# A change to a kernel

A Trainium2 kernel in raw Bass for eight cores. Each change is traced through the code before it is run; then its result is given, and at the end why.

## The reference

~~~python
import math
import jax, jax.numpy as jnp
from jax import lax
import numpy as np
D_MODEL = 2048
BATCH = 4
SEQ = 4096
DEPTH = 1
CHUNK = 64
Q_BLOCK = 128
EPS = 1e-6
NEG_INF = -1e30
ROPE_THETA = 10000.0
MLA_HEADS = 8
Q_LORA = 512
KV_LORA = 256
QK_NOPE = 128
QK_ROPE = 64
V_HEAD = 128
MLA_WIDTH = MLA_HEADS * V_HEAD
FOX_HEADS = 8
FOX_HEAD_DIM = 128
FOX_WIDTH = FOX_HEADS * FOX_HEAD_DIM
MIX_WIDTH = MLA_WIDTH + FOX_WIDTH
IN_SPLITS = (Q_LORA, KV_LORA, QK_ROPE, FOX_WIDTH, FOX_WIDTH, FOX_WIDTH, FOX_HEADS)
IN_DIM = sum(IN_SPLITS)
FFN_HIDDEN = ((8 * D_MODEL // 3 + 255) // 256) * 256
kernel_name = "hybrid_mla_fox_parallel_heads"
def rms_norm(x, g):
    xf = x.astype(jnp.float32)
    y = xf * lax.rsqrt(jnp.mean(xf * xf, axis=-1, keepdims=True) + EPS)
    return y.astype(x.dtype) * g
def apply_rope(x, cos, sin):
    half = x.shape[-1] // 2
    x1, x2 = x[..., :half], x[..., half:]
    return jnp.concatenate([x1 * cos - x2 * sin, x2 * cos + x1 * sin], axis=-1)
def block_attention(q, k, v, scale, causal_unit, log_decay=None):
    B, H, S, _ = q.shape
    dv = v.shape[-1]
    n_blocks = S // Q_BLOCK
    key_unit = jnp.arange(S) // causal_unit
    def one_block(i):
        start = i * Q_BLOCK
        q_i = lax.dynamic_slice_in_dim(q, start, Q_BLOCK, axis=2)
        t = start + jnp.arange(Q_BLOCK)
        s = jnp.einsum('bhqd,bhkd->bhqk', q_i, k).astype(jnp.float32) * scale
        if log_decay is not None:
            c_i = lax.dynamic_slice_in_dim(log_decay, start, Q_BLOCK, axis=2)
            s = s + c_i[..., :, None] - log_decay[..., None, :]
        allowed = key_unit[None, :] <= (t // causal_unit)[:, None]
        s = jnp.where(allowed, s, NEG_INF)
        p = jax.nn.softmax(s, axis=-1).astype(v.dtype)
        return jnp.einsum('bhqk,bhkd->bhqd', p, v)
    out = lax.map(one_block, jnp.arange(n_blocks))
    return out.transpose(1, 2, 0, 3, 4).reshape(B, H, S, dv)
def setup_inputs(seed: int = 0) -> dict:
    key = jax.random.key(seed)
    ks = jax.random.split(key, 20)
    def nrm(k, shape, fan_in):
        return jax.random.normal(k, shape, jnp.float32) * fan_in ** -0.5
    def gain(k, shape):
        return 1.0 + 0.02 * jax.random.normal(k, shape, jnp.float32)
    x = jax.random.normal(ks[0], (BATCH, SEQ, D_MODEL), jnp.float32)
    offset = jax.random.randint(ks[1], (BATCH,), 0, 4096, dtype=jnp.int32)
    positions = (jnp.arange(SEQ, dtype=jnp.int32)[None, :] + offset[:, None]).astype(jnp.int32)
    return {
        "x": x,
        "positions": positions,
        "g_attn_norm": gain(ks[2], (DEPTH, D_MODEL)),
        "w_in": nrm(ks[3], (DEPTH, D_MODEL, IN_DIM), D_MODEL),
        "b_forget": jax.random.uniform(ks[4], (DEPTH, FOX_HEADS), jnp.float32, 1.0, 4.0),
        "g_q_lat": gain(ks[5], (DEPTH, Q_LORA)),
        "w_uq": nrm(ks[6], (DEPTH, Q_LORA, MLA_HEADS * (QK_NOPE + QK_ROPE)), Q_LORA),
        "g_kv_lat": gain(ks[7], (DEPTH, KV_LORA)),
        "w_ukv": nrm(ks[8], (DEPTH, KV_LORA, MLA_HEADS * (QK_NOPE + V_HEAD)), KV_LORA),
        "g_out_mla": gain(ks[9], (DEPTH, MLA_WIDTH)),
        "g_out_fox": gain(ks[10], (DEPTH, FOX_WIDTH)),
        "w_out": nrm(ks[11], (DEPTH, MIX_WIDTH, D_MODEL), MIX_WIDTH),
        "g_ffn_norm": gain(ks[12], (DEPTH, D_MODEL)),
        "w_gate": nrm(ks[13], (DEPTH, D_MODEL, FFN_HIDDEN), D_MODEL),
        "w_up": nrm(ks[14], (DEPTH, D_MODEL, FFN_HIDDEN), D_MODEL),
        "w_down": nrm(ks[15], (DEPTH, FFN_HIDDEN, D_MODEL), FFN_HIDDEN),
        "g_final_norm": gain(ks[16], (D_MODEL,)),
    }
def reference(x, positions, g_attn_norm, w_in, b_forget, g_q_lat, w_uq, g_kv_lat,
              w_ukv, g_out_mla, g_out_fox, w_out, g_ffn_norm, w_gate, w_up, w_down,
              g_final_norm):
    B, S, _ = x.shape
    inv_freq = ROPE_THETA ** (-jnp.arange(0, QK_ROPE, 2, dtype=jnp.float32) / QK_ROPE)
    ang = positions.astype(jnp.float32)[..., None] * inv_freq
    cos = jnp.cos(ang)[:, :, None, :].astype(x.dtype)
    sin = jnp.sin(ang)[:, :, None, :].astype(x.dtype)
    split_idx = list(np.cumsum(IN_SPLITS)[:-1])
    for l in range(DEPTH):
        h = rms_norm(x, g_attn_norm[l])
        proj = h @ w_in[l]
        q_lat, kv_lat, k_rope, fq, fk, fv, f_logit = jnp.split(proj, split_idx, axis=-1)
        q = (rms_norm(q_lat, g_q_lat[l]) @ w_uq[l]).reshape(B, S, MLA_HEADS, QK_NOPE + QK_ROPE)
        q_nope, q_pe = q[..., :QK_NOPE], q[..., QK_NOPE:]
        q_pe = apply_rope(q_pe, cos, sin)
        kv = (rms_norm(kv_lat, g_kv_lat[l]) @ w_ukv[l]).reshape(B, S, MLA_HEADS, QK_NOPE + V_HEAD)
        k_nope, v_mla = kv[..., :QK_NOPE], kv[..., QK_NOPE:]
        k_pe = apply_rope(k_rope[:, :, None, :], cos, sin)
        k_pe = jnp.broadcast_to(k_pe, (B, S, MLA_HEADS, QK_ROPE))
        q_mla = jnp.concatenate([q_nope, q_pe], axis=-1).transpose(0, 2, 1, 3)
        k_mla = jnp.concatenate([k_nope, k_pe], axis=-1).transpose(0, 2, 1, 3)
        v_mla = v_mla.transpose(0, 2, 1, 3)
        o_mla = block_attention(q_mla, k_mla, v_mla, 1.0 / math.sqrt(QK_NOPE + QK_ROPE), CHUNK)
        o_mla = o_mla.transpose(0, 2, 1, 3).reshape(B, S, MLA_WIDTH)
        q_fox = fq.reshape(B, S, FOX_HEADS, FOX_HEAD_DIM).transpose(0, 2, 1, 3)
        k_fox = fk.reshape(B, S, FOX_HEADS, FOX_HEAD_DIM).transpose(0, 2, 1, 3)
        v_fox = fv.reshape(B, S, FOX_HEADS, FOX_HEAD_DIM).transpose(0, 2, 1, 3)
        log_f = jax.nn.log_sigmoid(f_logit.astype(jnp.float32) + b_forget[l].astype(jnp.float32))
        c = jnp.cumsum(log_f.transpose(0, 2, 1), axis=-1)
        o_fox = block_attention(q_fox, k_fox, v_fox, 1.0 / math.sqrt(FOX_HEAD_DIM), 1, c)
        o_fox = o_fox.transpose(0, 2, 1, 3).reshape(B, S, FOX_WIDTH)
        mixed = jnp.concatenate([rms_norm(o_mla, g_out_mla[l]), rms_norm(o_fox, g_out_fox[l])], axis=-1)
        x = x + mixed @ w_out[l]
        h2 = rms_norm(x, g_ffn_norm[l])
        x = x + (jax.nn.silu(h2 @ w_gate[l]) * (h2 @ w_up[l])) @ w_down[l]
    return rms_norm(x, g_final_norm)
~~~

## The kernel

This version passes the check below. Parts that the changes do not touch are left out, as marked.

~~~python
import contextlib
import math
import numpy as np
import concourse.bass as bass
import concourse.mybir as mybir
from concourse.bass_utils import run_bass_kernel_spmd
F32 = mybir.dt.float32
BF16 = mybir.dt.bfloat16
I32 = mybir.dt.int32
U8 = mybir.dt.uint8
AF = mybir.ActivationFunctionType
ALU = mybir.AluOpType
AX = mybir.AxisListType
D = 2048
S = 4096
NB = 32
NO = 16
FF = 5632
NCH = FF // 128
EPS = 1e-6
QSCALE = 1.0 / math.sqrt(192.0)
FSCALE = 1.0 / math.sqrt(128.0)
# ... lines 23 to 28 stand in the diff
    def __init__(self, eng, fn, dma_sem):
        self.eng = eng
        self.fn = fn
        self.deps = []
        self.needed = False
# ... lines 34 to 37 left out
class Prog:
# ... lines 39 to 45 left out
    def op(self, eng, fn, reads=(), writes=(), dma_sem=None):
        o = Op(eng, fn, dma_sem)
        deps = []
        for b in list(reads) + list(writes):
            if b not in self.state:
                self.state[b] = [list(self.inherit.get(_base(b), [])), []]
        for b in reads:
            deps.extend(self.state[b][0])
            if _base(b) == "ps":
                deps.extend(r for r in self.state[b][1] if r.eng != eng)
        for b in writes:
            st = self.state[b]
            deps.extend(st[0])
            deps.extend(st[1])
        seen = set()
        for d in deps:
            if id(d) in seen or d is o:
                continue
# ... lines 64 to 70 stand in the diff
        for b in reads:
            rl = self.state[b][1]
            if dma_sem is None:
                for i_ in range(len(rl)):
                    if rl[i_].eng == eng and rl[i_].dma_sem is None:
                        del rl[i_]
                        break
            rl.append(o)
        for b in writes:
            self.state[b] = [[o], []]
        tag = ("d", dma_sem) if dma_sem is not None else ("e", eng)
        for b in list(reads) + list(writes):
            self.touch.setdefault(_base(b), {})[tag] = o
        if dma_sem is not None:
            self.last_dma[dma_sem] = o
        self.ops[eng].append(o)
        return o
    def emit(self):
        nc = self.nc
        sem_names = set()
        for e in ENGS:
            for o in self.ops[e]:
                if o.dma_sem is not None:
                    sem_names.add("d_" + o.dma_sem)
        sem_names = sorted(sem_names)
        all_names = ["e_" + e for e in ENGS] + sem_names
        with contextlib.ExitStack() as st:
            sems = {n: st.enter_context(nc.semaphore(n)) for n in all_names}
            cnt = {n: 0 for n in all_names}
            for e in ENGS:
                for o in self.ops[e]:
                    if o.dma_sem is not None:
                        n = "d_" + o.dma_sem
# ... lines 104 to 109 left out
            blk = st.enter_context(nc.Block())
            def run(engobj, e):
                waited = {}
                for o in self.ops[e]:
# ... lines 114 to 118 left out
                    for n, v in need.items():
                        if waited.get(n, 0) >= v:
# ... lines 121 to 124 left out
                    if o.dma_sem is not None:
# ... lines 126 to 140 left out
        self.P = P
# ... lines 142 to 155 left out
        off = self.top
# ... lines 157 to 163 left out
        self.P.inherit[name] = inh
# ... lines 165 to 171 left out
    def at(self, name, shape, dt, off):
        self.uid += 1
        name = "%s#%d" % (name, self.uid)
        n = 1
        for s in shape:
            n *= s
        size = n * _DTSZ[dt]
        assert off % 64 == 0 and off + size <= ARENA_BYTES, (name, off, size)
        inh = []
        for (nm, o, s) in self.dead + self.live:
            if o < off + size and off < o + s:
                inh.extend(self.P.touch.get(nm, {}).values())
        self.P.inherit[name] = inh
        self.dead.append((name, off, size))
        v = self.a[:, off:off + size].bitcast(dt)
        if len(shape) == 2:
            v = v.rearrange("p (a b) -> p a b", a=shape[0])
        elif len(shape) == 3:
            v = v.rearrange("p (a b c) -> p a b c", a=shape[0], b=shape[1])
        return name, v
# ... lines 192 to 198 left out
def build_program():
# ... lines 200 to 226 left out
    tri_d = din("c_tri", [128, 128])
    ones_d = din("c_ones", [128, 128])
# ... lines 229 to 233 left out
    def scratch(name, shape, dt=BF16):
        return nc.dram_tensor(name, list(shape), dt, kind="Internal").ap()
    KTM = scratch("s_ktm", [8, 128, S])
    KTF = scratch("s_ktf", [8, 128, S])
    VM = scratch("s_vm", [S, 1024])
    VF = scratch("s_vf", [S, 1024])
    QTN = scratch("s_qtn", [8, 128, S // 2])
    QTP = scratch("s_qtp", [8, 64, S // 2])
    QTF = scratch("s_qtf", [8, 128, S // 2])
# ... lines 243 to 249 stand in the diff
    H2S = scratch("s_h2", [8, 128, 16, 128])
    with contextlib.ExitStack() as es:
        arena_t = es.enter_context(nc.sbuf_tensor("arena", [128, ARENA_BYTES], U8))
        ps_all = es.enter_context(nc.psum_tensor("bank", [128, 4096], F32))[:]
        banks = [ps_all[:, i * 512:(i + 1) * 512] for i in range(8)]
        P = Prog(nc)
        A = Arena(P, arena_t[:])
        BK = [("ps", i) for i in range(8)]
        def bf_bank(i):
            return banks[i][:].bitcast(BF16).rearrange("p (a b) -> p a b", a=8)
        def dma(q, out, in_, reads, writes, sem):
            return P.op(q, lambda e: e.dma_start(out=out, in_=in_), reads=reads, writes=writes, dma_sem=sem)
        def mm(out, lhsT, rhs, start, stop, reads, writes):
            return P.op("pe", lambda e: e.matmul(out, lhsT=lhsT, rhs=rhs, start=start, stop=stop), reads=reads, writes=writes)
        def tr(out, in_, reads, writes):
            return P.op("pe", lambda e: e.transpose(out=out, in_=in_, identity=identb), reads=list(reads) + [k_identb], writes=writes)
        def act(out, in_, func, reads, writes, bias=None, scale=None, accum=None):
            kw = {}
            if bias is not None:
                kw["bias"] = bias
            if scale is not None:
                kw["scale"] = scale
            if accum is not None:
                kw["accum_out"] = accum
            return P.op("act", lambda e: e.activation(out=out, in_=in_, func=func, **kw), reads=reads, writes=writes)
        def amul(out, in_, c, reads, writes):
            return P.op("act", lambda e: e.mul(out=out, in_=in_, mul=c), reads=reads, writes=writes)
        def tcopy(eng, out, in_, reads, writes):
            if eng == "act":
                return P.op("act", lambda e: e.copy(out=out, in_=in_), reads=reads, writes=writes)
            return P.op(eng, lambda e: e.tensor_copy(out=out, in_=in_), reads=reads, writes=writes)
        def tt(eng, out, in0, in1, op, reads, writes):
            return P.op(eng, lambda e: e.tensor_tensor(out=out, in0=in0, in1=in1, op=op), reads=reads, writes=writes)
# ... lines 283 to 288 left out
        def memset(eng, ap, val, writes):
            return P.op(eng, lambda e: e.memset(ap, val), writes=writes)
# ... lines 291 to 294 left out
        k_identf, identf = A.alloc("identf", [128], F32)
# ... lines 296 to 329 left out
        NT = 8
# ... lines 331 to 358 left out
        for ri, (tl, kt) in enumerate(((cosT, k_cos), (sinT, k_sin), (t1, k_t1))):
            for q in range(4):
                dma("act", ROPE[ri][:, q * 1024:(q + 1) * 1024], tl[q * 32:(q + 1) * 32, :], [kt], [("ROPE", ri, q)], "rope")
        rope_keys = [("ROPE", ri, q) for ri in range(3) for q in range(4)]
# ... lines 363 to 374 left out
        off_xs = A.live[-1][1]
        k_sq, sq = A.alloc("sq", [2, 4, 512], BF16)
        off_sq = A.live[-1][1]
# ... lines 378 to 384 left out
        k_cs, cs = A.alloc("cs", [512], F32)
# ... lines 386 to 396 left out
        def nbank():
            b = bkc_[0] % 7
            bkc_[0] += 1
            return b
# ... lines 401 to 555 left out
        for blk in range(1, 4):
# ... lines 557 to 561 left out
        q0 = [lambda: st0.__setitem__("ql", u_ql(0)), lambda: u_Q(0, 0), lambda: u_qln(0, st0["ql"])]
# ... lines 563 to 569 left out
        o_ = off_kl
# ... lines 571 to 576 left out
        kKT, KTb, kV, Vb = [], [], [], []
        for sl in range(2):
            k_, t_ = A.at("KT%d" % sl, [S], BF16, o_ + 57344 + sl * 20608)
            kKT.append(k_)
            KTb.append(t_)
            k_, t_ = A.at("V%d" % sl, [NB, 130], BF16, o_ + 65536 + sl * 20608)
# ... lines 583 to 593 left out
        for sl in range(2):
            memset("dve", Vb[sl][:, :, 128:130], 1.0, [(kV[sl], "ones")])
        o_ = off_h1
        k_bg, biasg = A.at("biasg", [4, NB, 8], F32, o_)
        k_wr, wrel = A.at("wrel", [NO, 8], F32, o_ + 4096)
        k_negc, negc = A.at("negc", [NB, 8], F32, o_ + 4608)
        k_maskF, maskF = A.at("maskF", [2, 2, 128], BF16, o_ + 5632)
        k_maskM, maskM = A.at("maskM", [2, 2, 128], F32, o_ + 7680)
        k_osb, osb = A.at("osb", [2, 4, 129], F32, o_ + 9728)
        k_rcb, rcb = A.at("rcb", [2, 4], F32, o_ + 13888)
        k_of, of32 = A.at("of32", [512], F32, o_ + 14336)
        o_ = off_xs
        k_trif, trif = A.at("trif", [128], F32, o_)
        k_onesf, onesf = A.at("onesf", [128], F32, o_ + 512)
        k_z, z = A.at("z", [NB, 8], F32, o_ + 1024)
        k_l, lpos = A.at("lpos", [NB, 8], F32, o_ + 2048)
        k_tb, tbc = A.at("tbc", [NB, 8], F32, o_ + 3072)
# ... lines 611 to 620 stand in the diff
        tt("dve", z, flog, bfg.unsqueeze(1).broadcast_to([128, NB, 8]), ALU.add, flog_keys + [k_bfg], [k_z])
        ts("dve", z, z, -80.0, None, ALU.max, None, [k_z], [k_z])
        act(lpos, z, AF.Exp, [k_z], [k_l], scale=-1.0)
        act(lpos, lpos, AF.Ln, [k_l, k_oneb], [k_l], bias=oneb, scale=1.0)
# ... lines 625 to 630 left out
        def c_chain1():
# ... lines 632 to 639 left out
            for a in range(1, NO):
                tt("dve", Sx[:, a, :], Sx[:, a - 1, :], psum_[:, a - 1, :], ALU.add, [(k_Sx, a - 1), k_ps], [(k_Sx, a)])
            sxk = [(k_Sx, a) for a in range(NO)]
            for o, view, oview in ((0, own_v, oth_v), (1, oth_v, own_v)):
                dv = g4(dlt[:, o, :].unsqueeze(2).broadcast_to([128, NO, 8]))
                tt("dve", view(pre), oview(tbc), dv, ALU.mult, [k_tb, k_dlt], [(k_pre, o)])
                tt("dve", view(pre), view(pre), g4(Sx), ALU.add, [(k_pre, o)] + sxk, [(k_pre, o)])
# ... lines 647 to 661 stand in the diff
        for f in lu[8:]:
# ... lines 663 to 669 stand in the diff
        k_PT, PT = A.at("PT", [8, 512], BF16, o_ + 36864)
        k_sq2, osq = A.at("osq", [512], F32, o_ + 45056)
        k_obf, obf = A.at("obf", [2, 4, 128], BF16, o_ + 47104)
# ... lines 673 to 680 stand in the diff
        k_kpeT, kpeT = A.at("kpeT", [S], BF16, o_ + 17408)
        QTs = ((k_Q0, QT0), (k_Q1, QT1))
        dma("sp", gout, g_out.partition_broadcast(128), [], [k_gout], "c12")
# ... lines 684 to 689 stand in the diff
        def head_loads(q, hi):
            if hi >= 16:
                return
            hh = HORD[hi]
            fox = hh >= 8
            h = hh % 8
            sl = hi % 2
            sx = q[0]
            kq, QT = QTs[sl]
            KTsrc, Vsrc, Qsrc = (KTF, VF_v, QTF) if fox else (KTM, VM_v, QTN)
            ktag, vtag, qtag = ("KTF", "VF", "QTF") if fox else ("KTM", "VM", "QTN")
            for i in range(4):
# ... lines 702 to 711 stand in the diff
        head_loads("pool", 1)
# ... lines 713 to 721 stand in the diff
            r = s2c[0] % 4
            s2c[0] += 1
# ... lines 724 to 733 stand in the diff
                mm(banks[b][:, 0:512], wuqp[:, k, o + c * 128:o + (c + 1) * 128], qnt[:, g, k], k == 0, k == 3, [k_wuqp, (k_qnt, g)], [BK[b]])
            dst, kd = ((qa, k_qa), (qb, k_qb))[half]
            stt("dve", dst, banks[b][:, 0:512], QSCALE, cq[:, half], ALU.mult, ALU.mult, [BK[b]] + [(k_cq, half, i) for i in range(4)], [kd])
            if half == 1:
                r = sslot()
                tt("dve", stg[:, r], qa, qb, ALU.add, [k_qa, k_qb], [(k_stg, r)])
                dma("sp", QTP_f[c * 128:(c + 1) * 128, g * 512:(g + 1) * 512], stg[:, r], [(k_stg, r)], [("QTP", c, g)], "stg%d" % r)
        def m_qn(g, h):
# ... lines 742 to 746 left out
            dma("sp", QTN[h][:, g * 512:(g + 1) * 512], stg[:, r], [(k_stg, r)], [("QTN", h, g)], "stg%d" % r)
        def m_kn(t, h):
            b = fbank()
            for k in range(2):
                mm(banks[b][:, 0:512], wkn[:, k, h * 128:(h + 1) * 128], kvn[:, t, k], k == 0, k == 1, [k_wkn, (k_kvn, t)], [BK[b]])
            r = sslot()
            tcopy("dve", stg[:, r], banks[b][:, 0:512], [BK[b]], [(k_stg, r)])
# ... lines 754 to 804 stand in the diff
            return [(k_PT, u["pslot"] + j) for j in range(len(u["tys"]))]
        def t_qk(u):
            sl = u["hi"] % 2
            fox = u["hh"] >= 8
            kq, QT = QTs[sl]
            W = 512 - 128 * u["i"]
            q0 = u["g"] * 512 + 128 * u["i"]
            for j, ty in enumerate(u["tys"]):
                n = blk_n(u["m"], ty)
# ... lines 814 to 819 stand in the diff
                       [k_kpeT, (k_kpeT, "z"), (k_QP, sl), (k_QP, sl, "z")], [BK[b]])
# ... lines 821 to 873 stand in the diff
            P.op("dve", lambda e, o=rcb[:, gs].unsqueeze(2), i_=osb[:, gs, :, 128:129]: e.reciprocal(out=o, in_=i_), reads=ok, writes=[(k_rcb, gs)])
            tt("dve", of3, osb[:, gs, :, 0:128], rcb[:, gs].unsqueeze(2).broadcast_to([128, 4, 128]), ALU.mult, ok + [(k_rcb, gs)], [k_of])
            tt("dve", obf[:, gs], of3, gout[:, hh * 128:(hh + 1) * 128].unsqueeze(1).broadcast_to([128, 4, 128]), ALU.mult, [k_of, k_gout], [(k_obf, gs)])
            tt("dve", osq, of32, of32, ALU.mult, [k_of], [k_sq2])
# ... lines 878 to 905 stand in the diff
        def pre_wo():
            for ct in range(4):
                k_, t_ = A.at("wo%d" % ct, [16, 512], BF16, off_kl + ct * 16384 if ct < 3 else off_fk)
                k_wo.append(k_)
                wo.append(t_)
                for q in range(4):
                    dma("pool", t_[:, q * 4:(q + 1) * 4, :], w_out_v[:, q * 4:(q + 1) * 4, ct * 512:(ct + 1) * 512], [], [(k_, q)], ("wkl%d" % q, "wvf%d" % q, "wfk%d" % q, "wfk%d" % (4 + q))[ct])
            for r in range(3):
                k_, t_ = A.at("xr%d" % r, [D], F32, (off_xs, off_xs + 8192, off_sq + 8192)[r])
# ... lines 915 to 921 left out
        def ot_load(gi):
            g = GORD[gi]
            sl = gi % 2
            if gi < 2:
                k_, t_ = A.at("OTg%d" % sl, [16, 512], BF16, off_kl + 57344 + sl * 20608)
                k_OTg.append(k_)
                OTg.append(t_)
            for i in range(2):
                dma("pool", OTg[sl][:, i * 8:(i + 1) * 8, :], OTS_v[:, i * 8:(i + 1) * 8, g * 512:(g + 1) * 512],
                    [("OTS", c, g) for c in range(i * 8, (i + 1) * 8)], [(k_OTg[sl], i)], "OTg%d_%d" % (sl, i))
        gcount = [0]
# ... lines 933 to 953 stand in the diff
                    fi += 1
            if step == nfox - 9:
                while fi < len(filler):
                    filler[fi][1]()
# ... lines 958 to 964 stand in the diff
        ot_load(1)
        A.release(p1_mark)
        A.release(attn_mark)
        k_ssum, ssum = A.alloc("ssum", [4, 8], F32)
        k_ss2, ss2 = A.alloc("ss2", [NO], F32)
        k_rs2, rs2 = A.alloc("rs2", [NO], F32)
        k_ss3, ss3 = A.alloc("ss3", [NO], F32)
# ... lines 972 to 978 left out
        for o in (off_h1, off_h1 + 4096, off_h1 + 8192, off_h1 + 12288, off_kl + 73856, off_sq + 25600):
            k_, t_ = A.at("wgu", [16, 128], BF16, o)
# ... lines 981 to 985 left out
        def gu_load(c):
            for j, wv in enumerate((w_gate_v, w_up_v)):
                sl = 2 * (c % 3) + j
# ... lines 989 to 1006 left out
        def norm2(bi):
            r, s_ = bi % 3, bi % 2
            xk = [(k_xr[r], ct) for ct in range(4)]
# ... lines 1010 to 1015 left out
        def norm2_tr(bi):
            s_ = bi % 2
            for half in range(2):
                tb = 6 + half
                bv = bf_bank(tb)
# ... lines 1021 to 1030 left out
        for bi in range(NO):
            if bi % 4 == 0:
                g = GORD[bi // 4]
                P.op("dve", lambda e, o=ssum[:, g], i_=ssq_att[:, 4 * g:4 * g + 4].rearrange("p a (q h) -> p (a q) h", q=2): e.tensor_reduce(out=o, in_=i_, axis=AX.X, op=ALU.add),
                     reads=[(k_ssa, g, hh) for hh in range(16)], writes=[(k_ssum, g)])
# ... lines 1036 to 1046 left out
        k_x1, x1 = A.at("x1", [8, D], F32, off_kl)
# ... lines 1048 to 1057 left out
        def ffn_unit(tg, c, tt_):
            sl = 2 * (c % 3)
# ... lines 1060 to 1069 left out
        def down(cs_, i):
            for ct in range(4):
                bk = 6 + dcnt[0] % 2
                dcnt[0] += 1
                for ci, c in enumerate(cs_):
                    ga = (c // 4) % 2
                    mm(banks[bk], aT[:, ga, c % 4, i * 128:(i + 1) * 128], wd[:, c % 8, ct * 512:(ct + 1) * 512], ci == 0, ci == len(cs_) - 1,
                       [(k_aT, ga, c % 4, i // 4), (k_wd, c % 8)], [BK[bk]])
                xs_ = x1[:, i, ct * 512:(ct + 1) * 512]
# ... lines 1079 to 1088 stand in the diff
            for i in range(8):
                dma("sp", x1[:, i, :], X1S[tg * 8 + i], [("X1S", tg * 8 + i)], [(k_x1, i, ct) for ct in range(4)], "xo%d" % i)
        x1_load(0)
        for tg in range(2):
            c0 = tg * NCH
            for g in range(NG):
                for cg in range(4):
# ... lines 1096 to 1101 left out
                    if c == 0:
                        norm2_tr(NO - 1)
                        dma("sp", gfin, g_fin.partition_broadcast(128), [], [k_gfin], "c14")
                if 1 <= g < NG - 1:
                    for i in range(8):
                        down(range(c0 + 4 * g - 4, c0 + 4 * g), i)
            if tg == 0:
                for i in range(8):
                    dma("sp", h2T[:, :, i * 128:(i + 1) * 128], H2S[i], [("H2S", i)], [(k_h2T, i, 0), (k_h2T, i, 1)], "h2l%d" % i)
# ... lines 1111 to 1116 stand in the diff
def own_blocks(par):
    r = []
    for j in range(8):
        r += [4 * j, 4 * j + 3] if par == 0 else [4 * j + 1, 4 * j + 2]
    return r
def key_order(par):
# ... lines 1123 to 1127 left out
def _consts(par):
    ob, tb = own_blocks(par), own_blocks(1 - par)
    p = np.arange(128)
    maskM = np.zeros((128, 2, 2, 128), np.float32)
# ... lines 1132 to 1137 left out
        for ty in range(2):
# ... lines 1139 to 1187 left out
        b, par = c // 2, c % 2
        ob, ko = own_blocks(par), key_order(par)
# ... lines 1190 to 1202 left out
        b, par = c // 2, c % 2
        out[b].reshape(NB, 128, D)[own_blocks(par)] = res.results[c]["out"].reshape(NO, 128, D)
    return out
~~~

## The check

Each version is built for the chip and then run in the instruction-level simulator with its race detector on. The run must end, and the outputs must be finite and agree with the reference within bounds. A version can fail by a data race, a semaphore race, a deadlock, NaN or inf, wrong values, a read of memory that it has not written, or a refusal by the build. The simulator fills memory that was never written with NaN and refuses most reads of bytes that still belong to an earlier tile.

## Change 1, to the kernel above

~~~diff
--- before.py
+++ after.py
@@ -23,6 +23,7 @@
 PI = float(np.pi)
 NEG = -1.0e30
 ARENA_BYTES = 211968
+GROUPED = ("c", "ca", "c2", "c3", "cs", "cq0", "cq1", "pos", "rope", "cb", "cl0", "cl1", "cr0", "cr1", "x0a")
 ENGS = ("pe", "act", "dve", "pool", "sp")
 class Op:
     __slots__ = ("eng", "fn", "deps", "needed", "count", "dma_sem")
@@ -64,7 +65,7 @@
             seen.add(id(d))
             if d.eng == "pe" and eng == "pe" and d.dma_sem is None and dma_sem is None:
                 continue
-            if d.dma_sem is not None:
+            if d.dma_sem is not None and d.dma_sem in GROUPED:
                 d = self.last_dma[d.dma_sem]
             d.needed = True
             o.deps.append(d)
@@ -243,7 +244,7 @@
     OTS = scratch("s_ots", [16, 128, S // 2])
     KPE = scratch("s_kpe", [64, S])
     ROPE = scratch("s_rope", [3, 32, S], F32)
-    CB = scratch("s_cb", [128, 128], F32)
+    CB = scratch("s_cb", [3, 8, NB, 128])
     KVN = scratch("s_kvn", [8, 128, 2, 512])
     QNT = scratch("s_qnt", [4, 128, 4, 512])
     X1S = scratch("s_x1", [NO, 128, D], F32)
@@ -611,10 +612,12 @@
         k_pre, pre = A.at("pre", [NB, 8], F32, o_ + 4096)
         k_ps, psum_ = A.at("pairs", [NO, 8], F32, o_ + 5120)
         k_Sx, Sx = A.at("Sx", [NO, 8], F32, o_ + 5632)
-        k_rel, rel = A.at("rel", [8, NO], F32, o_ + 6144)
-        k_relT, relT = A.at("relT", [128], F32, o_ + 6656)
-        dma("sp", trif, tri_d, [], [k_trif], "c2")
-        dma("sp", onesf, ones_d, [], [k_onesf], "c2")
+        k_dg, dg = A.at("dg", [8, NB], F32, o_ + 6144)
+        k_dgT, dgT = A.at("dgT", [2, 128], F32, o_ + 7168)
+        k_dr, dr = A.at("dr", [2, 128], F32, o_ + 8192)
+        k_dp, dp = A.at("dp", [3, 2, 128], BF16, o_ + 9216)
+        dma("pool", trif, tri_d, [], [k_trif], "c2")
+        dma("pool", onesf, ones_d, [], [k_onesf], "c2")
         dma("pool", maskF, maskF_d.rearrange("p (a b c) -> p a b c", a=2, b=2), [], [k_maskF], "c4")
         dma("sp", maskM, maskM_d.rearrange("p (a b c) -> p a b c", a=2, b=2), [], [k_maskM], "c3")
         flog_keys = [(k_flog, n) for n in range(NB)]
@@ -647,15 +650,24 @@
             tt("dve", negc, negc, pre, ALU.add, [k_negc, (k_pre, 0), (k_pre, 1)], [k_negc])
             for g in range(4):
                 tt("dve", biasg[:, g], negc, Sx[:, 4 * g:4 * g + 1, :].broadcast_to([128, NB, 8]), ALU.subtract, [k_negc] + sxk, [(k_bg, g)])
-                tt("dve", rel[:, :, 4 * g:4 * g + 4], Sx[:, 4 * g:4 * g + 1, :].broadcast_to([128, 4, 8]).rearrange("p i h -> p h i"),
-                   negc[:, 8 * g:8 * g + 4, :].rearrange("p i h -> p h i"), ALU.subtract, [k_negc] + sxk, [(k_rel, g)])
-            act(wrel.rearrange("p a h -> p h a"), rel, AF.Exp, [(k_rel, g) for g in range(4)], [k_wr])
+                tt("dve", dg[:, :, 8 * g:8 * g + 8], negc[:, 8 * g:8 * g + 8, :].rearrange("p i h -> p h i"),
+                   Sx[:, 4 * g:4 * g + 1, :].broadcast_to([128, 8, 8]).rearrange("p i h -> p h i"), ALU.subtract, [k_negc] + sxk, [(k_dg, g)])
+            act(wrel.rearrange("p (g i) h -> p g h i", g=4), dg.rearrange("p h (g o i) -> p g h o i", g=4, o=2)[:, :, :, 0], AF.Exp, [(k_dg, g) for g in range(4)], [k_wr], scale=-1.0)
         def c_chain2():
-            b = nbank()
-            P.op("pe", lambda e: e.transpose(out=banks[b][:, 0:128], in_=rel.rearrange("p h a -> p (h a)"), identity=identf),
-                 reads=[(k_rel, g) for g in range(4)] + [k_identf], writes=[BK[b]])
-            tcopy("dve", relT, banks[b][:, 0:128], [BK[b]], [k_relT])
-            dma("sp", CB, relT, [k_relT], ["CB"], "cb")
+            for j in range(2):
+                b = nbank()
+                P.op("pe", lambda e, b=b, j=j: e.transpose(out=banks[b][:, 0:128], in_=dg[:, 4 * j:4 * j + 4].rearrange("p h n -> p (h n)"), identity=identf),
+                     reads=[(k_dg, g) for g in range(4)] + [k_identf], writes=[BK[b]])
+                tcopy("dve", dgT[:, j], banks[b][:, 0:128], [BK[b]], [(k_dgT, j)])
+            dk = [(k_dgT, 0), (k_dgT, 1)]
+            tcopy("dve", dp[:, 0], dgT, dk, [(k_dp, 0)])
+            tt("dve", dr, dgT, dp[:, 0], ALU.subtract, dk + [(k_dp, 0)], [k_dr])
+            tcopy("dve", dp[:, 1], dr, [k_dr], [(k_dp, 1)])
+            tt("dve", dr, dr, dp[:, 1], ALU.subtract, [k_dr, (k_dp, 1)], [k_dr])
+            tcopy("dve", dp[:, 2], dr, [k_dr], [(k_dp, 2)])
+            for part in range(3):
+                for j in range(2):
+                    dma("sp", CB[part][4 * j:4 * j + 4].rearrange("h n t -> (h n) t"), dp[:, part, j], [(k_dp, part)], [("CB", part, j)], "cb")
         lu[6]()
         lu[7]()
         c_chain1()
@@ -663,7 +675,7 @@
             f()
         c_chain2()
         o_ = off_fk
-        k_cb, cb = A.at("cb", [2, S // 2], F32, o_)
+        k_cl, cl = A.at("cl", [2, S], BF16, o_)
         k_Q1, QT1 = A.at("QT1", [S // 2], BF16, o_ + 16384)
         k_QP, QP = A.at("QP", [2, S // 2], BF16, o_ + 20480)
         k_gout, gout = A.at("gout", [D], F32, o_ + 28672)
@@ -673,8 +685,12 @@
         o_ = off_sq
         k_OTh, OTh = A.at("OTh", [2, S // 2], BF16, o_)
         k_stg, stg = A.at("stg", [4, 512], BF16, off_xs)
-        k_vs2, vs2 = A.at("vs2", [2, 1024], BF16, off_xs + 4096)
-        k_cq, cq = A.at("cq", [2, 512], F32, off_xs + 8192)
+        k_vs2, vs2 = A.at("vs2", [4, 512], BF16, off_xs + 4096)
+        kcq, cqb = [], []
+        for r in range(2):
+            k_, t_ = A.at("cq%d" % r, [2, 512], F32, (off_xs + 8192, off_sq + 25600)[r])
+            kcq.append(k_)
+            cqb.append(t_)
         k_qa, qa = A.at("qa", [512], F32, off_xs + 12288)
         k_qb, qb = A.at("qb", [512], F32, off_xs + 14336)
         k_ssa, ssq_att = A.at("ssq_att", [NO, 16], F32, o_ + 16384)
@@ -684,6 +700,8 @@
         memset("dve", kpeT[64:128, :], 0.0, [(k_kpeT, "z")])
         for sl in range(2):
             memset("dve", QP[64:128, sl, :], 0.0, [(k_QP, sl, "z")])
+            memset("dve", QP[0:6, sl, :], 1.0, [(k_QP, sl)])
+            memset("dve", cl[0:6, sl, :], -1.0, [(k_cl, sl)])
         VM_v = VM.rearrange("(n p) c -> p n c", p=128)
         VF_v = VF.rearrange("(n p) c -> p n c", p=128)
         HORD = list(range(8, 16)) + list(range(8))
@@ -702,10 +720,12 @@
                 dma(q, KTb[sl][:, i * 1024:(i + 1) * 1024], KTsrc[h][:, i * 1024:(i + 1) * 1024],
                     [(ktag, h, 2 * i), (ktag, h, 2 * i + 1)], [(kKT[sl], i)], "KT%d_%d%s" % (sl, i, sx))
                 dma(q, Vb[sl][:, i * 8:(i + 1) * 8, 0:128], Vsrc[:, i * 8:(i + 1) * 8, h * 128:(h + 1) * 128],
-                    [(vtag, n) for n in range(i * 8, (i + 1) * 8)], [(kV[sl], i)], "V%d_%d%s" % (sl, i, sx))
+                    [(vtag, n) if fox else (vtag, n, h // 4) for n in range(i * 8, (i + 1) * 8)], [(kV[sl], i)], "V%d_%d%s" % (sl, i, sx))
             dma(q, QT, Qsrc[h], [(qtag, h, g) for g in range(4)], [kq], "QT%d%s" % (sl, sx))
             if fox:
-                dma(q, cb[:, sl], CB[h * 16:(h + 1) * 16].rearrange("a t -> (a t)").partition_broadcast(128), ["CB"], [(k_cb, sl)], "cbl%d%s" % (sl, sx))
+                ck = [("CB", part, h // 4) for part in range(3)]
+                dma(q, cl[3:6, sl, :], CB[:, h].rearrange("c n t -> c (n t)"), ck, [(k_cl, sl)], "cl%d" % sl)
+                dma(q, QP[0:3, sl, :].rearrange("p (g t) -> p g t", g=4), CB[:, h].rearrange("c (g o i) t -> c g o (i t)", g=4, o=2)[:, :, 0], ck, [(k_QP, sl)], "cr%d" % sl)
             else:
                 dma(q, QP[0:64, sl, :], QTP[h], [("QTP", h // 2, g) for g in range(4)], [(k_QP, sl)], "QP%d%s" % (sl, sx))
         head_loads("pool", 0)
@@ -713,9 +733,7 @@
         dma("pool", kpeT[0:64, :], KPE, [("KPE", t) for t in range(NT)], [k_kpeT], "kpe")
         fb_ = [0]
         def fbank():
-            b = 6 + fb_[0] % 2
-            fb_[0] += 1
-            return b
+            return 3
         QTP_f = QTP.rearrange("h d t -> (h d) t")
         s2c = [0]
         def sslot():
@@ -724,10 +742,12 @@
             return r
         def m_qtab(g):
             t = 2 * g
+            k_cq, cq = kcq[g % 2], cqb[g % 2]
             for j, rows in enumerate(((0, 0, 0, 0), (2, 1, 2, 1))):
                 for i, ri in enumerate(rows):
-                    dma("sp", cq[i * 32:(i + 1) * 32, j], ROPE[ri][:, t * 512:(t + 1) * 512], rope_keys, [(k_cq, j, i)], "cq")
+                    dma("sp", cq[i * 32:(i + 1) * 32, j], ROPE[ri][:, t * 512:(t + 1) * 512], rope_keys, [(k_cq, j, i)], "cq%d" % (g % 2))
         def m_qp(g, c, half):
+            k_cq, cq = kcq[g % 2], cqb[g % 2]
             b = fbank()
             o = half * 512
             for k in range(4):
@@ -754,51 +774,100 @@
             dma("sp", KTM[h][:, t * 512:(t + 1) * 512], stg[:, r], [(k_stg, r)], [("KTM", h, t)], "stg%d" % r)
         def m_v(t, blk, hf):
             n = t * 4 + blk
-            v = n % 2
+            v = vs2c[0] % 4
+            vs2c[0] += 1
             b = fbank()
             for k in range(2):
                 mm(banks[b][:, 0:512], kvn[:, t, k, blk * 128:(blk + 1) * 128], wkv[:, k, hf * 512:(hf + 1) * 512], k == 0, k == 1, [k_wkv, (k_kvn, t)], [BK[b]])
-            tcopy("dve" if hf == 0 else "act", vs2[:, v, hf * 512:(hf + 1) * 512], banks[b][:, 0:512], [BK[b]], [(k_vs2, v, hf)])
-            if hf == 1:
-                dma("sp", VM[n * 128:(n + 1) * 128, :], vs2[:, v], [(k_vs2, v, 0), (k_vs2, v, 1)], [("VM", n)], "vs2%d" % v)
-        filler = []
-        for t in range(NT):
-            for blk in range(4):
-                for hf in range(2):
-                    filler.append((430, lambda t=t, blk=blk, hf=hf: m_v(t, blk, hf)))
-            for h in range(8):
-                filler.append((430, lambda t=t, h=h: m_kn(t, h)))
-            if t % 2 == 0:
-                g = t // 2
-                filler.append((0, lambda g=g: m_qtab(g)))
-                for h in range(8):
+            tcopy("dve", vs2[:, v], banks[b][:, 0:512], [BK[b]], [(k_vs2, v)])
+            dma("sp", VM[n * 128:(n + 1) * 128, hf * 512:(hf + 1) * 512], vs2[:, v], [(k_vs2, v)], [("VM", n, hf)], "vs2%d" % v)
+        vs2c = [0]
+        filler = [(0, lambda: m_qtab(0))]
+        for g in range(4):
+            if g < 3:
+                filler.append((0, lambda g=g: m_qtab(g + 1)))
+            for c in range(4):
+                for half in range(2):
+                    filler.append((864, lambda g=g, c=c, half=half: m_qp(g, c, half)))
+        for hp in range(4):
+            if hp % 2 == 0:
+                for n in range(NB):
+                    filler.append((430, lambda n=n, hf=hp // 2: m_v(n // 4, n % 4, hf)))
+            for h in (2 * hp, 2 * hp + 1):
+                for t in range(NT):
+                    filler.append((430, lambda t=t, h=h: m_kn(t, h)))
+                for g in range(4):
                     filler.append((864, lambda g=g, h=h: m_qn(g, h)))
-                    filler.append((864, lambda g=g, h=h: m_qp(g, h // 2, h % 2)))
         def blk_n(m, ty):
             return (m // 4) * 8 + ty * 4 + m % 4
+        def head_order(fox):
+            off = {g: [(g, m, 0, False) for m in range(4 * g)] for g in range(4)}
+            dia = {g: [(g, 4 * g + i, i, True) for i in range(4)] for g in range(4)}
+            if fox:
+                r = []
+                for g in (3, 2, 1, 0):
+                    r += off[g] + dia[g]
+                return [(g, m, i, d, (ty,)) for (g, m, i, d) in r for ty in range(2)]
+            r = off[3][:4]
+            for k in range(4):
+                r += [dia[0][k], off[3][4 + k]]
+            for k in range(4):
+                r += [dia[3][k], off[3][8 + k]]
+            r += off[2][:2]
+            for k in range(4):
+                r += [dia[2][k], off[2][2 + k]]
+            r += off[2][6:]
+            for k in range(4):
+                r += [off[1][k], dia[1][k]]
+            return [(g, m, i, d, (0, 1)) for (g, m, i, d) in r]
         units = []
+        oset = [0]
         for hi, hh in enumerate(HORD):
-            for g in (3, 2, 1, 0):
-                ul = [(m, 0) for m in range(4 * g)] + [(4 * g + i, i) for i in range(4)]
-                lst_ = []
-                for (m, i) in ul:
-                    dia = m >= 4 * g
-                    if hh >= 8:
-                        lst_ += [(m, i, dia, (0,)), (m, i, dia, (1,))]
-                    else:
-                        lst_.append((m, i, dia, (0, 1)))
-                for ui, (m, i, dia, tys) in enumerate(lst_):
-                    units.append(dict(hi=hi, hh=hh, g=g, m=m, i=i, dia=dia, tys=tys, first=ui == 0, last=ui == len(lst_) - 1,
-                                      fdia=dia and not lst_[ui - 1][2] if ui else False,
-                                      stops=((i,) if dia and tys[-1] == 1 and i % 2 else (1, 3) if hh >= 8 and not dia and lst_[ui + 1][2] else ())))
-        slot_ = 0
+            fox = hh >= 8
+            ul = [dict(hi=hi, hh=hh, g=g, m=m, i=i, dia=d, tys=tys) for (g, m, i, d, tys) in head_order(fox)]
+            runs = {}
+            for u in ul:
+                rk = (u["g"], fox and u["dia"])
+                if rk not in runs:
+                    runs[rk] = []
+                runs[rk].append(u)
+            if fox:
+                sets = {}
+                for rk in runs:
+                    sets[rk] = oset[0] % 2
+                    oset[0] += 1
+            else:
+                p = oset[0] % 2
+                oset[0] += 1
+                sets = {(3, False): p, (0, False): 1 - p, (2, False): 1 - p, (1, False): p}
+            for rk, rl in runs.items():
+                seen, lastq = set(), {}
+                for u in rl:
+                    u["set"] = sets[rk]
+                    u["starts"] = []
+                    u["stops"] = []
+                    u["rlast"] = u is rl[-1]
+                    for q in range(u["i"], 4):
+                        if q // 2 not in seen:
+                            seen.add(q // 2)
+                            u["starts"].append(q)
+                        lastq[q // 2] = (u, q)
+                for (u, q) in lastq.values():
+                    u["stops"].append(q)
+            units += ul
+        slot_, mslot, pslot = 0, 0, 0
         for u in units:
-            w = len(u["tys"])
-            if w == 2 and slot_ % 2:
+            if u["hh"] >= 8:
+                u["slot"] = slot_ % 3
+                u["pslot"] = pslot % 8
                 slot_ += 1
-            u["slot"] = slot_ % 4
-            u["pslot"] = slot_ % 8
-            slot_ += w
+                pslot += 1
+            else:
+                u["slot"] = 2 * (mslot % 2)
+                mslot += 1
+                pslot += pslot % 2
+                u["pslot"] = pslot % 8
+                pslot += 2
         def bks(u):
             return [BK[u["slot"] + j] for j in range(len(u["tys"]))]
         def pks(u):
@@ -814,6 +883,7 @@
                 b = u["slot"] + j
                 mm(banks[b][:, 0:W], KTb[sl][:, n * 128:(n + 1) * 128], QT[:, q0:q0 + W], True, fox and not u["dia"], [(kKT[sl], n // 8), kq], [BK[b]])
                 if fox and u["dia"]:
+                    mm(banks[b][:, 0:W], cl[0:6, sl, n * 128:(n + 1) * 128], QP[0:6, sl, q0:q0 + W], False, False, [(k_cl, sl), (k_QP, sl)], [BK[b]])
                     mm(banks[b][:, 0:128], identb, maskF[:, u["i"] % 2, ty], False, True, [k_identb, k_maskF], [BK[b]])
                 if not fox:
                     mm(banks[b][:, 0:W], kpeT[:, n * 128:(n + 1) * 128], QP[:, sl, q0:q0 + W], False, True,
@@ -821,53 +891,49 @@
         def t_sm(u):
             fox = u["hh"] >= 8
             h = u["hh"] % 8
-            sl = u["hi"] % 2
             W = 512 - 128 * u["i"]
-            q0 = u["g"] * 512 + 128 * u["i"]
-            nt = len(u["tys"])
             s, p = u["slot"], u["pslot"]
-            par = u["i"] % 2
             if fox:
-                ty = u["tys"][0]
-                n = blk_n(u["m"], ty)
+                n = blk_n(u["m"], u["tys"][0])
                 if u["dia"]:
-                    tt("dve", banks[s][:, 0:W], banks[s][:, 0:W], cb[:, sl, q0:q0 + W], ALU.add, [BK[s], (k_cb, sl)], [BK[s]])
-                act(PT[:, p, 0:W], banks[s][:, 0:W], AF.Exp, [BK[s], (k_bg, u["g"])], [(k_PT, p)], bias=biasg[:, u["g"], n, h:h + 1], scale=1.0)
+                    act(PT[:, p, 0:W], banks[s][:, 0:W], AF.Exp, [BK[s]], [(k_PT, p)])
+                else:
+                    act(PT[:, p, 0:W], banks[s][:, 0:W], AF.Exp, [BK[s], (k_bg, u["g"])], [(k_PT, p)], bias=biasg[:, u["g"], n, h:h + 1], scale=1.0)
             else:
                 sv = ps_all[:, s * 512:(s + 2) * 512].rearrange("p (o q) -> p o q", o=2)
                 if u["dia"]:
-                    tt("dve", sv[:, :, 0:128], sv[:, :, 0:128], maskM[:, par], ALU.add, bks(u) + [k_maskM], bks(u))
+                    tt("dve", sv[:, :, 0:128], sv[:, :, 0:128], maskM[:, u["i"] % 2], ALU.add, bks(u) + [k_maskM], bks(u))
                 act(PT[:, p:p + 2, 0:W], sv[:, :, 0:W], AF.Exp, bks(u), pks(u))
         events = []
-        def obank(q):
-            return 4 + q // 2
         def t_pv(u, step):
             hi, hh, g, i = u["hi"], u["hh"], u["g"], u["i"]
             sl = hi % 2
             fox = hh >= 8
-            gs = gcount[0] % 2
-            two = fox and g > 0
-            if two and u["fdia"]:
-                for j in range(2):
-                    a = 4 * g + 2 * j
-                    tt("dve", osb[:, gs, 2 * j:2 * j + 2, :], banks[4 + j][:, 0:258].rearrange("p (q d) -> p q d", q=2),
-                       wrel[:, a:a + 2, hh - 8:hh - 7].broadcast_to([128, 2, 129]), ALU.mult, [BK[4 + j], k_wr], [(k_osb, gs, j)])
+            ob = 4 + 2 * u["set"]
             for j, ty in enumerate(u["tys"]):
                 n = blk_n(u["m"], ty)
                 for q in range(i, 4):
-                    b = obank(q)
+                    b = ob + q // 2
                     mm(banks[b][:, (q % 2) * 129:(q % 2) * 129 + 129], PT[:, u["pslot"] + j, (q - i) * 128:(q - i + 1) * 128], Vb[sl][:, n, 0:129],
-                       (u["first"] or two and u["fdia"]) and j == 0 and q % 2 == 0, j == len(u["tys"]) - 1 and q in u["stops"],
+                       j == 0 and q in u["starts"], j == len(u["tys"]) - 1 and q in u["stops"],
                        [(k_PT, u["pslot"] + j), (kV[sl], n // 8), (kV[sl], "ones")], [BK[b]])
-            if not u["last"]:
+            if not u["rlast"]:
+                return
+            gs = gcount[0] % 2
+            two = fox and g > 0
+            if two and not u["dia"]:
+                for j in range(2):
+                    a = 4 * g + 2 * j
+                    tt("dve", osb[:, gs, 2 * j:2 * j + 2, :], banks[ob + j][:, 0:258].rearrange("p (q d) -> p q d", q=2),
+                       wrel[:, a:a + 2, hh - 8:hh - 7].broadcast_to([128, 2, 129]), ALU.mult, [BK[ob + j], k_wr], [(k_osb, gs, j)])
                 return
             gcount[0] += 1
             for j in range(2):
-                bv = banks[4 + j][:, 0:258].rearrange("p (q d) -> p q d", q=2)
+                bv = banks[ob + j][:, 0:258].rearrange("p (q d) -> p q d", q=2)
                 if two:
-                    tt("dve", osb[:, gs, 2 * j:2 * j + 2, :], bv, osb[:, gs, 2 * j:2 * j + 2, :], ALU.add, [BK[4 + j], (k_osb, gs, j)], [(k_osb, gs, j)])
+                    tt("dve", osb[:, gs, 2 * j:2 * j + 2, :], bv, osb[:, gs, 2 * j:2 * j + 2, :], ALU.add, [BK[ob + j], (k_osb, gs, j)], [(k_osb, gs, j)])
                 else:
-                    tcopy("dve", osb[:, gs, 2 * j:2 * j + 2, :], bv, [BK[4 + j]], [(k_osb, gs, j)])
+                    tcopy("dve", osb[:, gs, 2 * j:2 * j + 2, :], bv, [BK[ob + j]], [(k_osb, gs, j)])
             ok = [(k_osb, gs, 0), (k_osb, gs, 1)]
             of3 = of32.rearrange("p (q d) -> p q d", q=4)
             os3 = osq.rearrange("p (q d) -> p q d", q=4)
@@ -878,28 +944,31 @@
             P.op("dve", lambda e, o=ssq_att[:, 4 * g:4 * g + 4, hh]: e.tensor_reduce(out=o, in_=os3, axis=AX.X, op=ALU.add),
                  reads=[k_sq2], writes=[(k_ssa, g, hh)])
             def do_tr():
-                b = fbank()
-                bv = bf_bank(b)
-                for q in range(4):
-                    tr(bv[:, q, :], obf[:, gs, q], [(k_obf, gs)], [BK[b]])
-                tcopy("dve", OTh[:, sl, g * 512:(g + 1) * 512], bv[:, 0:4, :].rearrange("p a b -> p (a b)"), [BK[b]], [(k_OTh, sl, g)])
-                dma("sp", OTS[hh][:, g * 512:(g + 1) * 512], OTh[:, sl, g * 512:(g + 1) * 512], [(k_OTh, sl, g)], [("OTS", hh, g)], "OTh%d_%d" % (sl, g))
-            events.append((step + (6 if fox else 4), do_tr))
-            if g == 0:
+                for j in range(2):
+                    b = ob + j
+                    tv = banks[b][:, 320:448].bitcast(BF16).rearrange("p (a d) -> p a d", a=2)
+                    for q in range(2):
+                        tr(tv[:, q, :], obf[:, gs, 2 * j + q], [(k_obf, gs)], [BK[b]])
+                    tcopy("dve", OTh[:, sl, g * 512 + j * 256:g * 512 + (j + 1) * 256], tv.rearrange("p a d -> p (a d)"), [BK[b]], [(k_OTh, sl, g, j)])
+                dma("sp", OTS[hh][:, g * 512:(g + 1) * 512], OTh[:, sl, g * 512:(g + 1) * 512], [(k_OTh, sl, g, 0), (k_OTh, sl, g, 1)], [("OTS", hh, g)], "OTh%d_%d" % (sl, g))
+            events.append((step + (6 if step < nfox else 3), do_tr))
+            ghead[hi] = ghead.get(hi, 0) + 1
+            if ghead[hi] == 4:
                 head_loads("pool", hi + 2)
+        ghead = {}
         def pe_cost(u):
             W = 512 - 128 * u["i"]
             c = 0
             for ty in u["tys"]:
-                c += (W / 2.4 + 3) * (1 if u["hh"] >= 8 else 2) + (W // 128) * 57
+                c += (W / 2.4 + 3) * (1 if u["hh"] >= 8 and not u["dia"] else 2) + (W // 128) * 57
             return c
         def act_cost(u):
             W = 512 - 128 * u["i"]
-            return 240 + 0.833 * W * len(u["tys"])
+            return (260 if u["hh"] >= 8 and not u["dia"] else 170) + 0.85 * W * len(u["tys"])
         w_out_v = w_out.rearrange("(c p) n -> p c n", p=128)
         OTS_v = OTS.rearrange("c d t -> d c t")
         k_wo, wo = [], []
-        GORD = (3, 2, 1, 0)
+        GORD = (3, 0, 2, 1)
         k_OTg, OTg = [], []
         k_xr, xr = [], []
         k_gffn, gffn = None, None
@@ -933,21 +1002,22 @@
         fi, credit = 0, 0.0
         U = len(units)
         nfox = sum(1 for u in units if u["hh"] >= 8)
+        extra = (sum(f[0] for f in filler) - sum(act_cost(u) - pe_cost(u) for u in units[:nfox - 12])) / (nfox - 12)
         for step in range(U + 8):
             if step < U:
                 t_qk(units[step])
                 t_sm(units[step])
             if step == nfox:
-                todo = range(nfox - 4, nfox)
+                todo = range(nfox - 3, nfox)
             else:
-                todo = [step - (4 if step < nfox else 2)]
+                todo = [step - (3 if step < nfox else 2)]
             for v in todo:
                 if 0 <= v < U and (step <= nfox or v >= nfox):
                     t_pv(units[v], step)
             while events and events[0][0] <= step:
                 events.pop(0)[1]()
             if step < nfox:
-                credit += act_cost(units[step]) - pe_cost(units[step])
+                credit += act_cost(units[step]) - pe_cost(units[step]) + extra
                 while fi < len(filler) and filler[fi][0] <= credit:
                     credit -= filler[fi][0]
                     filler[fi][1]()
@@ -958,7 +1028,7 @@
                     fi += 1
             if step == nfox + 20:
                 pre_wo()
-            if step == U - 16:
+            if step == U - 6:
                 ot_load(0)
         while events:
             events.pop(0)[1]()
@@ -1079,10 +1149,13 @@
                 tt("dve", xs_, banks[bk], xs_, ALU.add, [BK[bk], (k_x1, i, ct)], [(k_x1, i, ct)])
         def final(tg, i):
             bi = tg * 8 + i
-            a = GORD[bi // 4] * 4 + bi % 4
             xk = [(k_x1, i, ct) for ct in range(4)]
             act(sq5, x1[:, i, :], AF.Square, xk, [k_sq5, (k_ss3, bi)], accum=ss3[:, bi:bi + 1])
             rsqrt_mean(ss3[:, bi:bi + 1], (k_ss3, bi), D, rs3[:, bi:bi + 1], (k_rs3, bi), 1)
+        def final2(tg, i):
+            bi = tg * 8 + i
+            a = GORD[bi // 4] * 4 + bi % 4
+            xk = [(k_x1, i, ct) for ct in range(4)]
             stt("dve", x1[:, i, :], x1[:, i, :], rs3[:, bi:bi + 1], gfin, ALU.mult, ALU.mult, xk + [(k_rs3, bi), k_gfin], xk)
             dma("sp", out_d[a * 128:(a + 1) * 128, :], x1[:, i, :], xk, [("out", a)], "xo%d" % i)
         def x1_load(tg):
@@ -1111,6 +1184,9 @@
             for i in range(8):
                 down(range(c0 + NCH - 8, c0 + NCH), i)
                 final(tg, i)
+                if i > 0:
+                    final2(tg, i - 1)
+            final2(tg, 7)
             if tg == 0:
                 x1_load(1)
         return finish()
~~~

### Trace

1. The hunks in order.
- `GROUPED` is new. A DMA dependency is widened to `last_dma` only for those semaphore names; other names wait on their own count.
- `CB` becomes `[3, 8, NB, 128]` bf16.
- `rel`/`relT` give way to `dg`, `dgT`, `dr` and `dp` at off_xs+6144 to +10752. The `c2` loads move to the pool queue.
- `c_chain1` and `c_chain2` now build `dg`, a three-part bf16 split of it, and six `cb` stores.
- `cb` (f32) becomes `cl` (bf16) at off_fk. `vs2` becomes four 512-wide slots, and `cq` becomes two buffers.
- Memsets are added on rows 0:6 of `QP` and `cl`. Head loads use `cl%d` and `cr%d`.
- `fbank` always returns bank 3. The filler order, unit order, output bank sets, `starts`/`stops`, slots, `do_tr`, costs and `GORD` change.
- The PV lag is 3 for fox. `ot_load(0)` moves to U-6. `final` is split.

2. Is it safe to wait on a DMA's own count? The danger is two DMAs in flight on one semaphore, whose engine completions mix (the Trainium skill, DMA: Bandwidth & Descriptors).
- For `stg%d`, the slot's next DVE write waits for the previous DMA, so DMA k+1 cannot be issued before DMA k has landed. `vs2%d` has the same chain with four slots.
- `KT..`, `V..`, `QT..` and `QP..` issue once per load, and the next load waits for the PE readers and for the old writer.
- `OTh%d_%d` is per slot and group.
- The six `cb` stores, two `c2` loads and eight `cq0`/`cq1` loads do overlap, and all those names are in `GROUPED`.
- Several semaphores are used in left-out lines and cannot be judged.

3. Sizes. `dg` takes 8·32·4 = 1024 B (to 7168), `dgT` 1024 (to 8192), `dr` 1024 (to 9216) and `dp` 1536 (to 10752). This stays inside the 16384 B that `qb` later reaches. `cl` takes 2·4096·2 = 16384 B, which ends where `QT1` starts. At off_sq, `kpeT` runs from 17408 to 25600 and `cq1` from 25600 to 29696. The later `wgu` tile at that offset is made by `A.at` and inherits the touches of `cq1`. What was live there in the left-out allocations is not visible.

4. Is the fox bias algebra right? Rows 0:3 of `cl` are -1 against the query parts in `QP[0:3]`. Rows 3:6 of `cl` hold the key parts against the 1.0 rows of `QP`. The product is dg[key] - dg[query]. The old sum was `biasg` = negc - Sx for the key plus `rel` = Sx - negc for the query, the same quantity within one group g. Diagonal units keep key and query in one g. `wrel` = exp(-dg) over o=0 equals the old exp(rel).

5. Layout of `CB`. Transposing `dg[:, 4j:4j+4]` gives partition (h n) and free index t, which is stored to `CB[part][4j:4j+4]` as (h n) t. The query load takes `(g o i)` at o = 0. `blk_n` gives g·8 + ty·4 + i, so o is ty, and 4·512 = 2048 columns match `QP`. Keys `("CB", part, h // 4)` are the ones written, under j.

6. Who writes rows 0:6 before the PE reads them? The memsets use keys `(k_QP, sl)` and `(k_cl, sl)`. The DMAs use the same keys and so follow them, and the matmul reads both. Rows 3:6 of `QP` stay 1 across fox heads. At hi = 8 the `QP[0:64]` load overwrites all of them after the PE readers, and rows 64:128 keep the zeros. The operands start at partition 0 with K = 6, and the memset starts at 0. DMA may start at partition 3.

7. Score accumulation on a diagonal unit. K·Q has start true and stop false, the bias matmul false/false, and the mask false/true over columns 0:128. When W > 128, no matmul with stop true writes the other columns. The PSUM page says `last_mm` has no observable effect, and the passing code already left those columns so.

8. PV starts. Unit i=0 gives `starts` = [0, 2]. q=0 clears the bank, then q=1 overwrites at columns 129 to 257 because its bits are clear. Every run begins with i=0: off-diagonal for g>0, `dia[0][0]` for g=0, and a fox diagonal run at i=0, ty=0. Fox sets `stops` at i=1, ty=1 (q=1) and i=3, ty=1 (q=3). MLA g=3 ends on off[3][11], with q=1 and q=3 at j=1.

9. The transposes now land in output banks, at columns 320:448. A 2-byte transpose clears the bank's bits as `first_mm` does (the Trainium skill, PSUM). Is any group open there at that time?
- Fox, first head: runs of 24, 8, 16, 8, 8, 8, 8 units on sets 0, 1, 0, 1, 0, 1, 0. g=3 dia (set 1) is transposed 6 steps after its end, and set 1 reopens 16 units later. The tightest case is g=2 or g=1, where set 1 reopens after 8 units, still beyond 6.
- Seven runs per head make the next head start on set 1, so its 3off follows 0dia on the other set.

10. The fox to MLA transition. nfox = 640, and head 7 uses sets 1, 0, 1, 0, 1, 0, 1. g=1 ends at unit 631 with PV at step 634 and event 640 on set 0. MLA unit 640 gets its PV at step 642 on set 0, after it. g=0 has its PV at step 640 and event 643 on set 1; MLA dia0[0] is unit 644, with PV at 646. Units 637 to 639 are flushed at 640, step 641 does nothing, and 642 takes 640, so no unit is lost or repeated.

11. MLA, relative steps, 40 units. With p=0, g0 ends at unit 10, event 15, set 1, and g2 opens set 1 at unit 20. g3 ends at 19, event 24, set 0, and g1 opens at 32. g2 ends at 31, event 36, set 1, and the next head opens set 1 at PV step 42. g1 ends at 39, event 44, set 0, and the next head's g0 opens set 0 at unit 44, PV step 46. The margin is 2 steps. `obf` and `osb` alternate with at least 8 steps between ends and the events come sooner, so no overwrite.

12. Do head loads come after their filler stores are recorded? Key lookup creates an empty state if not. `head_loads(8)` fires at about step 562. Filler totals 32·864 + 64·430 + 64·430 + 32·864 = 110336, and `extra` spreads it over 628 steps, so about 98000 is spent by then. Head 8 needs 27648 + 13760 + 3440 + 3456 = 48304. Head 9 loads at step 640, after the flush at 631. `("VM", n, 0)` for heads 0 to 3 is written in the hp=0 pass.

13. `m_qtab(g+1)` refills buffer (g+1)%2, whose last readers are `m_qp(g-1)`, already recorded. `vs2c` is assigned after `m_v` is defined but before it is called.

14. Score banks. Fox uses 0 to 2, filler 3, outputs 4 to 7, and MLA pairs 0/1 and 2/3. Bank keys order each reuse across engines, and `ps` reads also depend on other engines' readers.

15. The tail. `ot_load(0)` at U-6 needs g=3 of head 15: unit U-21, PV U-19, event U-16. It covers KT0 and V0, last read by head 14. `ot_load(1)` takes GORD[1]=0 after the drained events. `final2` reads `rs3` written by the earlier `final` and stores block by block; `final2(tg, 7)` precedes `x1_load(1)`. Left-out users of the group order are unseen.

16. Weighing. No printed line gives a fault. The riskiest new access is the transpose into an output bank, where clearing bits would ruin an open sum. It is closed by `events.append((step + (6 if step < nfox else 3), do_tr))` against the set alternation in steps 9 to 11. What remains is the unseen semaphore names outside `GROUPED` and the unseen tile under `cq1`. The forecast is a pass.

Verdict before the run: it passes the check (chance of passing: 80 in 100).

### Result

The version passed the check. It also gave the right result on a Trainium2 chip.

## Why change 1 passed

A near version produced NaN or inf:

~~~text
NonfiniteError: s_ktm has 65536 nan elements, 50%
~~~

From that version to this one (the hunks that bear on the fault; 3 others are left out):

~~~diff
--- before.py
+++ after.py
@@ -775,25 +775,28 @@
         def m_v(t, blk, hf):
             n = t * 4 + blk
-            v = n % 2
+            v = vs2c[0] % 4
+            vs2c[0] += 1
             b = fbank()
             for k in range(2):
                 mm(banks[b][:, 0:512], kvn[:, t, k, blk * 128:(blk + 1) * 128], wkv[:, k, hf * 512:(hf + 1) * 512], k == 0, k == 1, [k_wkv, (k_kvn, t)], [BK[b]])
-            tcopy("dve", vs2[:, v, hf * 512:(hf + 1) * 512], banks[b][:, 0:512], [BK[b]], [(k_vs2, v, hf)])
-            if hf == 1:
-                dma("sp", VM[n * 128:(n + 1) * 128, :], vs2[:, v], [(k_vs2, v, 0), (k_vs2, v, 1)], [("VM", n)], "vs2%d" % v)
+            tcopy("dve", vs2[:, v], banks[b][:, 0:512], [BK[b]], [(k_vs2, v)])
+            dma("sp", VM[n * 128:(n + 1) * 128, hf * 512:(hf + 1) * 512], vs2[:, v], [(k_vs2, v)], [("VM", n, hf)], "vs2%d" % v)
+        vs2c = [0]
         filler = [(0, lambda: m_qtab(0))]
-        for t in range(NT):
-            for blk in range(4):
-                for hf in range(2):
-                    filler.append((430, lambda t=t, blk=blk, hf=hf: m_v(t, blk, hf)))
-            for h in range(8):
-                filler.append((430, lambda t=t, h=h: m_kn(t, h)))
-            if t % 2 == 0:
-                g = t // 2
-                if g < 3:
-                    filler.append((0, lambda g=g: m_qtab(g + 1)))
-                for h in range(8):
+        for g in range(4):
+            if g < 3:
+                filler.append((0, lambda g=g: m_qtab(g + 1)))
+            for c in range(4):
+                for half in range(2):
+                    filler.append((864, lambda g=g, c=c, half=half: m_qp(g, c, half)))
+        for hp in range(4):
+            if hp % 2 == 0:
+                for n in range(NB):
+                    filler.append((430, lambda n=n, hf=hp // 2: m_v(n // 4, n % 4, hf)))
+            for h in (2 * hp, 2 * hp + 1):
+                for t in range(NT):
+                    filler.append((430, lambda t=t, h=h: m_kn(t, h)))
+                for g in range(4):
                     filler.append((864, lambda g=g, h=h: m_qn(g, h)))
-                    filler.append((864, lambda g=g, h=h: m_qp(g, h // 2, h % 2)))
         def blk_n(m, ty):
             return (m // 4) * 8 + ty * 4 + m % 4
@@ -1000,4 +1003,5 @@
         U = len(units)
         nfox = sum(1 for u in units if u["hh"] >= 8)
+        extra = (sum(f[0] for f in filler) - sum(act_cost(u) - pe_cost(u) for u in units[:nfox - 12])) / (nfox - 12)
         for step in range(U + 8):
             if step < U:
@@ -1014,5 +1018,5 @@
                 events.pop(0)[1]()
             if step < nfox:
-                credit += act_cost(units[step]) - pe_cost(units[step])
+                credit += act_cost(units[step]) - pe_cost(units[step]) + extra
                 while fi < len(filler) and filler[fi][0] <= credit:
                     credit -= filler[fi][0]
~~~

The version could most easily have broken where `head_loads` reads scratch tensors that filler work writes. `Prog.op` creates an empty state for a key nobody has written, so a load recorded before its store gets no dependency and reads unwritten DRAM. This rule comes from the code.

`head_loads("pool", hi + 2)` records the load for MLA head 0 at step 562. Two things put its stores earlier. The filler is head-major: after the `m_qp` entries, the first `hp` pass gives V's first half, then `for t in range(NT)` of `m_kn` and the `m_qn` of head 0. That is 27648 + 13760 + 3440 + 3456 = 48304 of 110336. The term `+ extra` adds the shortfall of the cost differences, so that the whole total is paid for over 628 steps, and about 98000 is spent by then.

In the near version `for t in range(NT)` was outermost and credit lacked `extra`, so the late `t` of every head came last. One K load covers 128 × 1024 = 131072 elements, two values of `t`. The message's 65536 NaN in `s_ktm` at 50% is exactly one 512-column store missing. The chunk was likely caught with `t = 2i` written and `2i + 1` not; the message does not name which.

The trace in hindsight. Step 12 decided it: it asked whether head loads come after their stores are recorded, and its sums recount (110336, 562, 48304, flush at 631). Step 8 is incomplete, not wrong: its fox stops describe diagonal runs; an off-diagonal run stops q=1 and q=3 on its last unit. Steps 9 to 11 recount too, with the 2-step margin at the MLA head change. Steps 2, 3 and 15 left unseen semaphore names, the tile formerly under `cq1` and later users of the group order; the pass in the simulator settles these for the check, and the correct chip run shows no harm there. Step 16 ranked the transposes as riskiest, while the near run broke at step 12's place.

To carry over. When stores are issued as paced filler and the dependency tracker gives an unwritten key an empty state, compare the filler spent at the step that records each load with the position of that load's last store in the filler list.
